# Tensor-engine instruction order, filler matmuls and waits from the last router logits to the start of the expert loop

A Trainium2 kernel in raw Bass, reviewed for correctness before it was run.

## The reference

~~~python
import jax
import jax.numpy as jnp
from jax import lax
import numpy as np
D_MODEL = 1024
BATCH = 1
SEQ = 256
DEPTH = 2
N_META = 16
LEAD = 128
PAD = LEAD - N_META
Q_BLOCK = 128
CHUNK = 64
EPS = 1e-6
NEG_INF = -1e30
MLA_HEADS = 8
MLA_Q_LORA = 256
MLA_KV_LORA = 128
MLA_NOPE = 64
MLA_ROPE = 32
MLA_V = 64
MLA_QK = MLA_NOPE + MLA_ROPE
MLA_VW = MLA_HEADS * MLA_V
ROPE_THETA = 10000.0
GLA_HEADS = 4
GLA_DK = 64
GLA_DV = 128
GLA_KW = GLA_HEADS * GLA_DK
GLA_VW = GLA_HEADS * GLA_DV
GLA_GATE_RANK = 16
GLA_GATE_NORM = 16.0
HGRN_HEADS = 4
HGRN_DK = 128
HGRN_DV = 128
HGRN_KW = HGRN_HEADS * HGRN_DK
HGRN_VW = HGRN_HEADS * HGRN_DV
N_BRANCH = 3
IN_SPLITS = (MLA_Q_LORA, MLA_KV_LORA, MLA_ROPE, GLA_KW, GLA_KW, GLA_VW, GLA_GATE_RANK, GLA_VW, HGRN_KW, HGRN_KW, HGRN_VW, HGRN_VW, N_BRANCH * D_MODEL)
IN_COLS = sum(IN_SPLITS)
D_FF = 2816
N_EXPERTS = 8
TOP_K = 2
D_EXPERT = 3584
MOE_BLOCK = 128
N_DENSE = (DEPTH + 1) // 2
N_MOE = DEPTH // 2
kernel_name = 'hybrid_mla_gla_hgrn2_moe_block'
def rmsnorm(x, g):
    xf = x.astype(jnp.float32)
    y = xf * lax.rsqrt(jnp.mean(xf * xf, axis=-1, keepdims=True) + EPS)
    return (y * g.astype(jnp.float32)).astype(x.dtype)
def rope(x, pos):
    half = x.shape[-1] // 2
    inv = ROPE_THETA ** (-jnp.arange(half, dtype=jnp.float32) / half)
    ang = pos.astype(jnp.float32)[:, None] * inv[None, :]
    cos = jnp.cos(ang)[None, :, None, :]
    sin = jnp.sin(ang)[None, :, None, :]
    xf = x.astype(jnp.float32)
    x1, x2 = xf[..., :half], xf[..., half:]
    return jnp.concatenate([x1 * cos - x2 * sin, x1 * sin + x2 * cos], axis=-1).astype(x.dtype)
def causal_block_attention(q, k, v):
    B, L, H, dq = q.shape
    padw = ((0, 0), (PAD, 0), (0, 0), (0, 0))
    qp, kp, vp = (jnp.pad(t, padw) for t in (q, k, v))
    Lp = L + PAD
    nb = Lp // Q_BLOCK
    key_pos = jnp.arange(Lp)
    key_ok = key_pos >= PAD
    q_blocks = qp.reshape(B, nb, Q_BLOCK, H, dq).transpose(1, 0, 2, 3, 4)
    scale = dq ** -0.5
    def attend(args):
        qb, i = args
        s = jnp.einsum('bqhd,bkhd->bhqk', qb, kp).astype(jnp.float32) * scale
        q_pos = i * Q_BLOCK + jnp.arange(Q_BLOCK)
        mask = (key_pos[None, :] <= q_pos[:, None]) & key_ok[None, :]
        p = jax.nn.softmax(jnp.where(mask, s, NEG_INF), axis=-1).astype(vp.dtype)
        return jnp.einsum('bhqk,bkhd->bqhd', p, vp)
    o = lax.map(attend, (q_blocks, jnp.arange(nb)))
    o = o.transpose(1, 0, 2, 3, 4).reshape(B, Lp, H, v.shape[-1])
    return o[:, PAD:]
def chunk_gated_linear_attention(q, k, v, log_g):
    dtype = v.dtype
    B, L, H, dk = q.shape
    dv = v.shape[-1]
    Lp = L + PAD
    N = Lp // CHUNK
    padw = ((0, 0), (PAD, 0), (0, 0), (0, 0))
    def to_chunks(t):
        return jnp.pad(t.astype(jnp.float32), padw).reshape(B, N, CHUNK, H, t.shape[-1])
    q, k, v, log_g = (to_chunks(t) for t in (q, k, v, log_g))
    b = jnp.cumsum(log_g, axis=2)
    b_ref = b[:, :, CHUNK // 2 - 1:CHUNK // 2]
    b_last = b[:, :, CHUNK - 1:CHUNK]
    causal = jnp.tril(jnp.ones((CHUNK, CHUNK), dtype=bool))
    a = jnp.einsum('bnihd,bnjhd->bnhij', q * jnp.exp(b - b_ref), k * jnp.exp(b_ref - b))
    a = jnp.where(causal, a, 0.0)
    o_intra = jnp.einsum('bnhij,bnjhv->bnihv', a, v)
    d_state = jnp.einsum('bnjhd,bnjhv->bnhdv', k * jnp.exp(b_last - b), v)
    decay = jnp.exp(b_last[:, :, 0])
    def step(S, inp):
        ds_n, dec_n = inp
        return dec_n[..., None] * S + ds_n, S
    _, s_prev = lax.scan(step, jnp.zeros((B, H, dk, dv), jnp.float32),
                         (jnp.moveaxis(d_state, 1, 0), jnp.moveaxis(decay, 1, 0)))
    s_prev = jnp.moveaxis(s_prev, 0, 1)
    o_inter = jnp.einsum('bnihd,bnhdv->bnihv', q * jnp.exp(b), s_prev)
    o = (o_intra + o_inter).reshape(B, Lp, H, dv)[:, PAD:]
    return o.astype(dtype)
def mla_branch(x_dq, x_dkv, x_kr, cq_norm, w_uq, ckv_norm, w_ukv, q_norm, k_norm):
    B, L, _ = x_dq.shape
    pos = jnp.arange(L, dtype=jnp.int32)
    q = (rmsnorm(x_dq, cq_norm) @ w_uq).reshape(B, L, MLA_HEADS, MLA_QK)
    kv = (rmsnorm(x_dkv, ckv_norm) @ w_ukv).reshape(B, L, MLA_HEADS, MLA_NOPE + MLA_V)
    k_rope = jnp.broadcast_to(x_kr[:, :, None, :], (B, L, MLA_HEADS, MLA_ROPE))
    k = jnp.concatenate([kv[..., :MLA_NOPE], k_rope], axis=-1)
    v = kv[..., MLA_NOPE:]
    q = rmsnorm(q, q_norm)
    k = rmsnorm(k, k_norm)
    q = jnp.concatenate([q[..., :MLA_NOPE], rope(q[..., MLA_NOPE:], pos)], axis=-1)
    k = jnp.concatenate([k[..., :MLA_NOPE], rope(k[..., MLA_NOPE:], pos)], axis=-1)
    return causal_block_attention(q, k, v).reshape(B, L, MLA_VW)
def gla_branch(x_q, x_k, x_v, x_gd, x_r, w_g2, b_g, o_norm):
    B, L, _ = x_q.shape
    log_g = jax.nn.log_sigmoid((x_gd @ w_g2 + b_g).astype(jnp.float32)) / GLA_GATE_NORM
    q = x_q.reshape(B, L, GLA_HEADS, GLA_DK) * (GLA_DK ** -0.5)
    k = x_k.reshape(B, L, GLA_HEADS, GLA_DK)
    v = x_v.reshape(B, L, GLA_HEADS, GLA_DV)
    o = chunk_gated_linear_attention(q, k, v, log_g.reshape(B, L, GLA_HEADS, GLA_DK))
    return rmsnorm(o, o_norm).reshape(B, L, GLA_VW) * jax.nn.silu(x_r)
def hgrn2_branch(x_q, x_f, x_i, x_g, lower_bound, o_norm):
    B, L, _ = x_q.shape
    f = lower_bound + (1.0 - lower_bound) * jax.nn.sigmoid(x_f.astype(jnp.float32))
    log_f = jnp.log(f)
    k = 1.0 - f
    q = jax.nn.silu(x_q)
    o = chunk_gated_linear_attention(q.reshape(B, L, HGRN_HEADS, HGRN_DK), k.reshape(B, L, HGRN_HEADS, HGRN_DK),
                                     x_i.reshape(B, L, HGRN_HEADS, HGRN_DV), log_f.reshape(B, L, HGRN_HEADS, HGRN_DK))
    return rmsnorm(o, o_norm).reshape(B, L, HGRN_VW) * jax.nn.silu(x_g)
def swiglu(u, w_gate, w_up, w_down):
    return (jax.nn.silu(u @ w_gate) * (u @ w_up)) @ w_down
def moe_swiglu(u, w_router, b_router, w_gate, w_up, w_down):
    B, L, D = u.shape
    T = B * L
    A = T * TOP_K
    xt = u.reshape(T, D)
    logits = (xt @ w_router + b_router).astype(jnp.float32)
    top_val, top_idx = lax.top_k(logits, TOP_K)
    gate = jax.nn.softmax(top_val, axis=-1)
    e_flat = top_idx.reshape(A)
    tok_flat = jnp.repeat(jnp.arange(T, dtype=jnp.int32), TOP_K)
    order = jnp.argsort(e_flat)
    e_sorted = e_flat[order]
    counts = jnp.bincount(e_flat, length=N_EXPERTS)
    start = jnp.cumsum(counts) - counts
    padded = (counts + MOE_BLOCK - 1) // MOE_BLOCK * MOE_BLOCK
    pend = jnp.cumsum(padded)
    pstart = pend - padded
    dest = pstart[e_sorted] + jnp.arange(A) - start[e_sorted]
    n_blocks = -(-A // MOE_BLOCK) + N_EXPERTS
    P = n_blocks * MOE_BLOCK
    slot_tok = jnp.zeros((P,), jnp.int32).at[dest].set(tok_flat[order])
    slot_w = jnp.zeros((P,), jnp.float32).at[dest].set(gate.reshape(A)[order])
    block_expert = jnp.minimum(jnp.searchsorted(pend, jnp.arange(n_blocks) * MOE_BLOCK, side='right'), N_EXPERTS - 1)
    def expert_block(args):
        tok, e = args
        xb = xt[tok]
        hb = jax.nn.silu(xb @ w_gate[e]) * (xb @ w_up[e])
        return hb @ w_down[e]
    y_slots = lax.map(expert_block, (slot_tok.reshape(n_blocks, MOE_BLOCK), block_expert))
    y_slots = y_slots.reshape(P, D) * slot_w[:, None].astype(u.dtype)
    return jnp.zeros((T, D), u.dtype).at[slot_tok].add(y_slots).reshape(B, L, D)
def setup_inputs(seed: int = 0) -> dict:
    key = jax.random.key(seed)
    keys = iter(jax.random.split(key, 40))
    f32 = jnp.float32
    def w(shape, fan_in):
        return jax.random.normal(next(keys), shape, f32) * (fan_in ** -0.5)
    def gain(shape):
        return 1.0 + 0.02 * jax.random.normal(next(keys), shape, f32)
    def small(shape, s):
        return s * jax.random.normal(next(keys), shape, f32)
    return {
        'x': jax.random.normal(next(keys), (BATCH, SEQ, D_MODEL), f32),
        'meta_tokens': small((N_META, D_MODEL), 1.0),
        'attn_norm': gain((DEPTH, D_MODEL)),
        'w_in': w((DEPTH, D_MODEL, IN_COLS), D_MODEL),
        'mla_cq_norm': gain((DEPTH, MLA_Q_LORA)),
        'w_mla_uq': w((DEPTH, MLA_Q_LORA, MLA_HEADS * MLA_QK), MLA_Q_LORA),
        'mla_ckv_norm': gain((DEPTH, MLA_KV_LORA)),
        'w_mla_ukv': w((DEPTH, MLA_KV_LORA, MLA_HEADS * (MLA_NOPE + MLA_V)), MLA_KV_LORA),
        'mla_q_norm': gain((DEPTH, MLA_QK)),
        'mla_k_norm': gain((DEPTH, MLA_QK)),
        'w_gla_g2': w((DEPTH, GLA_GATE_RANK, GLA_KW), GLA_GATE_RANK),
        'b_gla_g': small((DEPTH, GLA_KW), 0.1),
        'gla_o_norm': gain((DEPTH, GLA_DV)),
        'hgrn_lower_bounds': small((DEPTH, HGRN_KW), 0.1),
        'hgrn_o_norm': gain((DEPTH, HGRN_DV)),
        'w_mla_o': w((DEPTH, MLA_VW, D_MODEL), MLA_VW),
        'w_gla_o': w((DEPTH, GLA_VW, D_MODEL), GLA_VW),
        'w_hgrn_o': w((DEPTH, HGRN_VW, D_MODEL), HGRN_VW),
        'w_out': w((DEPTH, D_MODEL, D_MODEL), D_MODEL),
        'ffn_norm': gain((DEPTH, D_MODEL)),
        'w_ff_gate': w((N_DENSE, D_MODEL, D_FF), D_MODEL),
        'w_ff_up': w((N_DENSE, D_MODEL, D_FF), D_MODEL),
        'w_ff_down': w((N_DENSE, D_FF, D_MODEL), D_FF),
        'w_router': w((N_MOE, D_MODEL, N_EXPERTS), D_MODEL),
        'b_router': small((N_MOE, N_EXPERTS), 0.01),
        'w_exp_gate': w((N_MOE, N_EXPERTS, D_MODEL, D_EXPERT), D_MODEL),
        'w_exp_up': w((N_MOE, N_EXPERTS, D_MODEL, D_EXPERT), D_MODEL),
        'w_exp_down': w((N_MOE, N_EXPERTS, D_EXPERT, D_MODEL), D_EXPERT),
    }
def reference(x, meta_tokens, attn_norm, w_in, mla_cq_norm, w_mla_uq, mla_ckv_norm, w_mla_ukv, mla_q_norm, mla_k_norm,
              w_gla_g2, b_gla_g, gla_o_norm, hgrn_lower_bounds, hgrn_o_norm, w_mla_o, w_gla_o, w_hgrn_o, w_out,
              ffn_norm, w_ff_gate, w_ff_up, w_ff_down, w_router, b_router, w_exp_gate, w_exp_up, w_exp_down):
    B = x.shape[0]
    meta = jnp.broadcast_to(meta_tokens[None].astype(x.dtype), (B, N_META, D_MODEL))
    h = jnp.concatenate([meta, x], axis=1)
    L = h.shape[1]
    lbs = jax.nn.softmax(hgrn_lower_bounds.astype(jnp.float32), axis=0)
    lbs = jnp.cumsum(lbs, axis=0) - lbs[0]
    offsets = np.cumsum(IN_SPLITS)[:-1]
    for layer in range(DEPTH):
        u = rmsnorm(h, attn_norm[layer])
        (mla_dq, mla_dkv, mla_kr, gla_q, gla_k, gla_v, gla_gd, gla_r,
         hgrn_q, hgrn_f, hgrn_i, hgrn_g, gate_logits) = jnp.split(u @ w_in[layer], offsets, axis=-1)
        o_mla = mla_branch(mla_dq, mla_dkv, mla_kr, mla_cq_norm[layer], w_mla_uq[layer], mla_ckv_norm[layer],
                           w_mla_ukv[layer], mla_q_norm[layer], mla_k_norm[layer])
        o_gla = gla_branch(gla_q, gla_k, gla_v, gla_gd, gla_r, w_gla_g2[layer], b_gla_g[layer], gla_o_norm[layer])
        o_hgrn = hgrn2_branch(hgrn_q, hgrn_f, hgrn_i, hgrn_g, lbs[layer], hgrn_o_norm[layer])
        gates = jax.nn.sigmoid(gate_logits).reshape(B, L, N_BRANCH, D_MODEL)
        mixed = (gates[:, :, 0] * (o_mla @ w_mla_o[layer])
                 + gates[:, :, 1] * (o_gla @ w_gla_o[layer])
                 + gates[:, :, 2] * (o_hgrn @ w_hgrn_o[layer]))
        h = h + mixed @ w_out[layer]
        u = rmsnorm(h, ffn_norm[layer])
        if layer % 2 == 0:
            i = layer // 2
            h = h + swiglu(u, w_ff_gate[i], w_ff_up[i], w_ff_down[i])
        else:
            i = layer // 2
            h = h + moe_swiglu(u, w_router[i], b_router[i], w_exp_gate[i], w_exp_up[i], w_exp_down[i])
    return h[:, N_META:]
_drawn_inputs = setup_inputs
def setup_inputs(seed=0):
    import zlib
    import numpy as np
    out = dict(_drawn_inputs(seed))
    spreads = {}
    factors = {'mla_cq_norm': 8.0,
     'mla_ckv_norm': 4.665,
     'mla_q_norm': 6.479,
     'mla_k_norm': 8.0,
     'hgrn_lower_bounds': 16.973,
     'hgrn_o_norm': 3.103,
     'gla_o_norm': 3.77,
     'b_router': 23.187}
    for name, (base, spread) in spreads.items():
        noise = np.random.default_rng([zlib.crc32(name.encode()), seed]).standard_normal(out[name].shape)
        drawn = base * np.exp(spread * noise) if base else spread * noise
        out[name] = jnp.asarray(drawn.astype(out[name].dtype))
    for name, factor in factors.items():
        out[name] = (out[name] * factor).astype(out[name].dtype)
    return out
~~~

## The kernel before

This version passed the check below.

Parts that the change does not touch are left out, as marked.

~~~python
from contextlib import ExitStack
import concourse.bass as bass
import numpy as np
from concourse import mybir
F32, F32R, I32 = mybir.dt.float32, mybir.dt.float32r, mybir.dt.int32
ALU = mybir.AluOpType
ACT = mybir.ActivationFunctionType
AX = mybir.AxisListType
P = 128
D = 1024
KD = D // P
META = 16
SEQ = 256
T = META + SEQ
DEPTH = 2
EPS = 1e-6
NEG = -1e30
GUARD = 40.0
HEADS, NOPE, ROPE, VDIM = 8, 64, 32, 64
QK = NOPE + ROPE
CH = 64
NCH = 5
LP = NCH * CH
OFF = CH - META
GLA_DK = 64
FF = 2816
NF = FF // P
NE = 8
DE = 3584
SWAP = np.roll(np.arange(ROPE), ROPE // 2)
COL = dict(dq=0, dkv=256, kr=384, gq=416, gk=672, gv=928, gd=1440, r=1456,
           hq=1968, hf=2480, hi=2992, hg=3504, gate=4016)
BLOCKS = ((0, META), (META, P), (META + P, P))
RAW, HI, LOOK, LOOK_LO = 6, 4, 3, 2
MRAW = 14
AHEAD = 2
ROWS = 32
N_T = 3
HALVES = (2, 3)
CAPS = tuple(ROWS * n for n in HALVES)
CAP = ROWS * N_T
PAIR_CAP = sum(CAPS)
FIRST_T = (0, HALVES[0])
TILES = sum(HALVES)
NQ = P // ROWS
MAX_PAIRS = 8
DQ = D // NQ
STRIPS = ((0, 1024), (1024, 1024), (2048, 1024), (3072, 512))
WIDE = STRIPS[:-1]
BOTH = 2
HALF_P = P // 2
N_DN = DE // P // 2
# ... lines 53 to 61 left out
GATE_UP, GATE_END, UP_END = expert_order()
GU = len(GATE_UP)
ITEM = GU + N_DN
PAIR = 2 * ITEM
SCATTER_AT = 2
GATHER_AT = 12
TURNED_AT = 16
LOOP_SLOT = 16
MORE = (-1, 64, 128, 192, 1e9), (0, 64, 96, 160, 224)
FEW = (1, 1, 1, 1, 0), (1, -1, 1, 1, 1)
MANY = (0, 0, 0, 0, 0), (0, 1, 0, 0, 0)
STEPS = len(FEW[0])
# ... lines 74 to 86 left out
PCOL = {}
# ... lines 88 to 94 left out
NPAR = param_columns()
# ... lines 96 to 178 left out
LATE = dict(ss=(0, 1), vm=(1, 0), qk=(0, 1), nrm=(0, 1), sc=(2, 1), rc=(1, 0), pt=(1, 1), pv=(0, 1),
# ... lines 180 to 211 left out
def bass_hybrid_trunk(nc, A, out):
    jobs, shares = build_schedule()
    NG = len(jobs)
# ... lines 215 to 230 left out
    PE_PART = {"ss", "vm", "qk", "nrm", "sc", "pt", "pv", "gz", "vt", "kt", "ds", "a", "o", "n"}
    ACT_PART = {"ss", "vm", "qk", "nrm", "sc", "rc", "pt", "ot", "gz", "pre", "scan", "mul1", "mul2", "vt", "kt",
                "o"}
    DVE_PART = {"ss", "qk", "ks", "nrm", "sc", "rc", "pt", "pv", "ot", "gz", "scan", "mul1", "mul2", "mul3", "kt",
# ... lines 235 to 237 left out
    MLA_NAMES = {"ss", "vm", "qk", "ks", "nrm", "sc", "rc", "pt", "pv", "ot"}
# ... lines 239 to 246 left out
    ORDER = {1: 0, 2: 1, 0: 2}
# ... lines 248 to 251 left out
    with ExitStack() as ctx:
        def sb(name, shape, dt=F32, c=ctx):
            return c.enter_context(nc.sbuf_tensor(name, shape, dt))
        def sem(name):
            return ctx.enter_context(nc.semaphore(name))
        bank = [ctx.enter_context(nc.psum_tensor(f"bank{i}", [P, 512], F32)) for i in range(8)]
        hT = sb("hT", [P, KD, T])
        mixed = sb("mixed", [P, KD, T])
        rr = sb("rr", [P, T])
        C = sb("C", [P, A["consts"].shape[1]])
# ... lines 262 to 283 left out
        UH = sb("UH", [P, KD, T], F32R, mix)
        UL = sb("UL", [P, KD, T], F32R, mix)
        ez = sb("ez", [P, 2, T], c=mix)
        tok = ExitStack()
        OH = sb("OH", [P, 4, T], F32R, tok)
        OL = sb("OL", [P, 4, T], F32R, tok)
        Q, K, G, B, X, QE, KE = (sb(n, [P, 2, LP], c=tok) for n in ("Q", "K", "G", "B", "X", "QE", "KE"))
# ... lines 291 to 293 left out
        VT = sb("VT", [P, 4, T], c=tok)
        V = sb("V", [P, 2, 512], c=tok)
        V0 = sb("V0", [P, 512], c=tok)
        KLT = sb("KLT", [P, 4, 256], c=tok)
        S = sb("S", [P, 4, 4, P], c=tok)
        AT = sb("AT", [P, 2, 3 * P], c=tok)
        AT_RT = sb("AT_RT", [P, 2, T], c=tok)
# ... lines 301 to 303 left out
        O = sb("O", [P, 2, 4, T], c=tok)
# ... lines 305 to 321 left out
        OT = sb("OT", [P, 4, T], c=tok)
        tok.close()
        dense = ExitStack()
        HH = sb("HH", [P, NF, T], F32R, dense)
        HL = sb("HL", [P, NF, T], F32R, dense)
        XH = sb("XH", [P, KD, T], F32R, dense)
        XL = sb("XL", [P, KD, T], F32R, dense)
# ... lines 329 to 356 left out
        MC = sb("MC", [P, A["moe_consts"].shape[1]])
# ... lines 358 to 363 left out
        slot_rows = nc.dram_tensor("slot_rows", (P, 8), F32, kind="Internal").ap()
# ... lines 365 to 386 left out
        router_landed = sem("router_landed")
        moe_const, turned_u, turned_h = sem("moe_const"), sem("turned_u"), sem("turned_h")
        u_whole, u_hi, u_split = sem("u_whole"), sem("u_hi"), sem("u_split")
        utok_made, acc_loaded = sem("utok_made"), sem("acc_loaded")
        logits_ready, router_diff, router_exp = sem("logits_ready"), sem("router_diff"), sem("router_exp")
        chosen, ranked, items_ready = sem("chosen"), sem("ranked"), sem("items_ready")
# ... lines 393 to 397 left out
        scattered, added, last_scattered, last_added = (
            sem("scattered"), sem("added"), sem("last_scattered"), sem("last_added"))
        x_gathered, x_front, x_back = sem("x_gathered"), sem("x_front"), sem("x_back")
        chunk_done, sg_made, h_made, h_turned = sem("chunk_done"), sem("sg_made"), sem("h_made"), sem("h_turned")
        y_made = sem("y_made")
# ... lines 403 to 438 left out
        def _(sp):
            def load_chunk(e, k):
                sp.dma_start(chunk[k % MRAW][:], expert_chunk(e, k)).then_inc(mlanded[k % MRAW], 16)
            def first_chunks(g):
                last_wo = J(DEPTH - 1, "wo", 3)
                if g == NG - AHEAD - 1:
                    sp.wait_ge(stream_done, last_wo["part"] + last_wo["parts"])
                    sp.wait_ge(mix_done, 16 * DEPTH)
                    sp.dma_start(MC[:], A["moe_consts"]).then_inc(moe_const, 16)
                if NG - AHEAD - 1 <= g < NG - 1:
                    load_chunk(0, g - (NG - AHEAD - 1))
            for n in range(KD // 2):
                sp.dma_start(hT[:, 2 * n:2 * n + 2, :], A["tokens"][:, 2 * n:2 * n + 2, :]).then_inc(x_landed[n], 16)
            sp.dma_start(par[:], A["params"]).then_inc(par_landed, 16)
            for g, (layer, kind, i) in enumerate(jobs):
# ... lines 454 to 523 left out
        def _(act):
            st = Steps(act, act_step)
            A_ = nc.scalar.activation
# ... lines 527 to 534 left out
            def square(phase, m):
                if phase == 0:
                    act.wait_ge(x_landed[m // 2], 16)
                else:
                    drained(act, norm_after[phase] + m)
                A_(gt[:, m, :], hT[:, m, :], ACT.Square).then_inc(norm_sq, 1)
            def raw_hi(m):
                drained(act, norm_after[1] + m)
                A_(XH[:, m, :], hT[:, m, :], ACT.Copy,
                   scale=par[:, 0, PCOL["ffn"] + m:PCOL["ffn"] + m + 1]).then_inc(x_hi, 1)
            def root(phase):
# ... lines 546 to 564 left out
            def evacuate(g):
# ... lines 566 to 587 left out
                elif kind == "fg":
                    x = ez[:, j["silu"] % 2, c]
                    drained(act, o)
                    A_(x, x, ACT.Silu).then_inc(fg_silu, 1)
                elif kind in ("q", "r", "hg"):
                    if j["silu"] >= 2:
                        act.wait_ge(silu_done, j["silu"] - 1)
                    sigmoid(ez[:, j["silu"] % 2, c], ps, exp_made, (logit_read, j["exp"] + 1))
                elif kind == "gate":
                    b, m = divmod(i, 8)
# ... lines 598 to 667 left out
            def la(unit, name, i):
                scale = 1.0 / 16 if unit % 3 == 0 else 1.0
                layer = unit // 3
                L = bank[6 + i % 2]
# ... lines 672 to 728 left out
            phase = 1
            for g in range(NG):
                if g + LOOK < NG:
                    split_hi(g + LOOK)
                if g in norm_before:
# ... lines 734 to 767 left out
            for half in range(2):
                act.wait_ge(turned_h, half + 1)
                A_(acc[:, 0, half * 512:(half + 1) * 512], bank[2 + half][:], ACT.Copy).then_inc(acc_loaded, 1)
            act.wait_ge(x_gathered, 1)
            A_(xt[:, 0:HALVES[0], 0:4, :], bank[4][:, 0:4 * CAPS[0]].rearrange("p (k t r) -> p t k r", k=4, r=ROWS),
               ACT.Copy).then_inc(x_front, 1)
            for half in range(2):
                act.wait_ge(turned_h, half + 3)
                A_(acc[:, 1, half * 512:(half + 1) * 512], bank[6 + half][:], ACT.Copy).then_inc(acc_loaded, 1)
            act.wait_ge(count_ready, 2)
            n_pairs = act.value_load(nit_i[0:1, 0:1], min_val=1, max_val=MAX_PAIRS)
            act.sem_inc(sg_made, 1)
            act.preload_act_table_set("silu_and_others")
            with nc.Fori(0, n_pairs, engines=bass.OrderedEngineSet([act.engine]), hint_back_edge=True) as i:
                for h, tiles in enumerate(HALVES):
                    t0 = FIRST_T[h]
                    for k in range(ITEM):
                        if h == 0 and k in (GATHER_AT, GU):
# ... lines 786 to 788 left out
                            A_(xt[:, a:b, 0:4, :], bank[6][:, 0:4 * ROWS * (b - a)].rearrange(
                                "p (k t r) -> p t k r", k=4, r=ROWS), ACT.Copy).then_inc(x_front, 1)
                        if k in GATE_END:
                            s_ = GATE_END.index(k)
# ... lines 793 to 806 left out
        def _(dve):
            st = Steps(dve, dve_step)
            E = nc.vector
            TT, TS, STT, CP = E.tensor_tensor, E.tensor_scalar, E.scalar_tensor_tensor, E.tensor_copy
# ... lines 811 to 817 left out
            def norm(phase, gain):
                dve.wait_ge(norm_r, phase + 1)
                for k in range(KD + 2):
                    if k < KD:
                        STT(mixed[:, k, :], hT[:, k, :], gain[:, k:k + 1], rr[:], ALU.mult, ALU.mult).then_inc(u_whole, 1)
                    if k >= 2:
                        m = k - 2
# ... lines 825 to 843 left out
            def evacuate(g):
# ... lines 845 to 898 left out
                elif kind in ("wout", "fd"):
                    m = i if kind == "wout" else i // 3
                    dve.wait_ge(stream_done, j["part"] + 1)
                    TT(hT[:, m, c], hT[:, m, c], ps, ALU.add).then_inc(free, 1)
                    if kind == "wout" and layer == DEPTH - 1:
                        drained(dve, o)
                        TS(mixed[:, m, c], hT[:, m, c], gains[-1][:, m:m + 1], None, ALU.mult).then_inc(u_whole, 1)
                elif kind == "fg":
                    dve.wait_ge(stream_done, j["part"] + 1)
                    if i == 0:
                        dve.wait_ge(norm_r, 2)
                    if i >= 2:
                        dve.wait_ge(silu_done, j["silu"] - 1)
                    TT(ez[:, j["silu"] % 2, :], ps, rr[:], ALU.mult).then_inc(free, 1)
                elif kind == "fu":
                    dve.wait_ge(stream_done, j["part"] + 1)
                    st.wait()
                    x = ez[:, j["silu"] % 2, :]
                    TT(x, x, ps, ALU.mult).then_inc(free, 1)
                    drained(dve, o)
# ... lines 919 to 921 left out
            def raw_lo(m):
                dve.wait_ge(x_hi, m + 1)
                STT(XL[:, m, :], hT[:, m, :], par[:, 0, PCOL["ffn"] + m:PCOL["ffn"] + m + 1],
                    XH[:, m, :].bitcast(F32), ALU.mult, ALU.subtract).then_inc(x_ready, 1)
            def finish(g):
# ... lines 927 to 930 left out
                if kind == "fg":
                    x = ez[:, j["silu"] % 2, :]
                    dve.wait_ge(fg_silu, i + 1)
                    st(TT(x, x, rr[:], ALU.mult))
# ... lines 935 to 949 left out
                elif kind == "q":
                    dve.wait_ge(exp_made, j["exp"] + 1)
                    drained(dve, o)
                    x = Q[:, i % 2, OFF:LP]
                    TT(x, ez[:, j["silu"] % 2, :], x, ALU.mult).then_inc(silu_done, 1)
                elif kind in ("r", "hg"):
                    dve.wait_ge(exp_made, j["exp"] + 1)
                    drained(dve, o)
                    x = ez[:, j["silu"] % 2, c]
                    st(TT(x, x, O[:, 0 if kind == "r" else 1, i, c], ALU.mult))
                    st.wait()
# ... lines 961 to 1040 left out
            def la(unit, name, i):
                layer, u = divmod(unit, 3)
                L = bank[6 + i % 2]
# ... lines 1044 to 1127 left out
                elif name == "n":
# ... lines 1129 to 1131 left out
                    TS(where[:, asks(layer):], L[:, asks(layer):T], g, None, ALU.mult).then_inc(la_dve, 1)
            E.memset(ez[:], 0.0).then_inc(zero_made, 1)
            st(E.memset(guard[:], GUARD))
            E.memset(eps[:], EPS).then_inc(zeroed, 1)
            zero_pads()
            for m in range(1, KD, 2):
                dve.wait_ge(x_landed[m // 2], 16)
                st(TT(gt[:, m, :], hT[:, m, :], hT[:, m, :], ALU.mult))
                dve.wait_ge(norm_sq, squares_of_act(0, m - 1))
                st.wait()
# ... lines 1142 to 1167 left out
            phase = 1
            for g in range(NG):
                if g in ff_start:
                    raw_lo(KD - 1)
                if g + LOOK_LO < NG:
                    split_lo(g + LOOK_LO)
                if g in norm_before:
# ... lines 1175 to 1190 left out
            R = lambda n: rt[:, n, :, :]
# ... lines 1192 to 1318 left out
            st.wait()
            dve.wait_ge(acc_loaded, 4)
            dve.wait_ge(count_ready, 2)
            n_pairs = dve.value_load(nit_i[0:1, 0:1], min_val=1, max_val=MAX_PAIRS)
# ... lines 1323 to 1396 left out
        def _(pe):
            MM, TR = pe.matmul, pe.transpose
# ... lines 1399 to 1460 left out
            def mla(layer, name, i):
# ... lines 1462 to 1488 left out
                elif name == "nrm":
# ... lines 1490 to 1492 left out
                    M = Ma if p else Mb
# ... lines 1494 to 1500 left out
                    pe.wait_ge(mla_dve, N(layer, "nrm", i, "dve"))
                    q_, k_ = qk[:, p, 0, :], qk[:, p, 1, :]
                    MM(Ma[:, 0:272], q_[:, 144:272], k_, start=True, stop=True)
                    ins = MM(Ma[:, 272:416], q_[:, 16:144], k_[:, 0:144], start=True, stop=True)
                    if asks(layer) == 0:
                        ins = MM(Ma[:, 416:432], q_[:, 0:P], k_[:, 0:16], start=True, stop=True)
                    ins.then_inc(mla_psum, 1)
                elif name == "pt":
                    pe.wait_ge(mla_act, N(layer, "rc", i, "act"))
                    TR(Mb[:, 0:128], pr[:, p, 288:416], ident)
                    TR(Mb[:, 128:256], pr[:, p, 16:144], ident)
                    TR(Mb[:, 256:384], pr[:, p, 144:272], ident)
                    TR(Ma[:, 144:272], pr[:, p, 0:P], ident)
                    ins = TR(Ma[:, 16:144], pr[:, p, 272:272 + P], ident)
                    if asks(layer) == 0:
                        ins = TR(Ma[0:META, 0:16], pr[0:META, p, 416:432], ident[0:META, 0:META])
                    ins.then_inc(mla_psum, 1)
                elif name == "pv":
                    pe.wait_ge(mla_act, N(layer, "pt", i, "act"))
                    pe.wait_ge(mla_dve, N(layer, "pt", i, "dve"))
                    for b, (lo_, keys) in enumerate(((asks(layer), ptm), (META, ptf), (META + P, ptf))):
                        for q in range(2):
                            c = slice((i - 1 + q) * VDIM, (i + q) * VDIM)
                            w_ = (slice(asks(layer), T), slice(0, 256), slice(256, 384))[b]
                            ins = MM(bank[2][VDIM * q:VDIM * q + VDIM, lo_:T], vtok[:, b, c], keys[:, q, w_],
                                     start=b == 0, stop=b == 2)
                    ins.then_inc(mla_psum, 1)
            def la(unit, name, i):
                layer, u = divmod(unit, 3)
                L = bank[6 + i % 2]
                nh = heads_of(unit)
                if name == "gz":
                    drained(pe, J(layer, "gd", 0)["out"])
                    pe.wait_ge(small_landed, 48 * (layer + 1))
                    if layer:
                        pe.wait_ge(la_dve, N(unit - 1, "n", 1, "dve"))
                    for t in range(2):
                        ins = MM(bank[6 + t][:, 0:T], wg2[:, t * P:(t + 1) * P], gdT[:], start=True, stop=True)
                    ins.then_inc(la_psum, 1)
                elif name == "vt":
                    if i == 0:
                        o = J(layer, "v", 3 if u == 0 else 5 + 2 * (u - 1))["out"]
                        drained(pe, o)
                        drained(pe, o - 1)
                    if i == 2:
                        pe.wait_ge(la_act, N(unit, "vt", 0, "act"))
                    elif u == 0:
                        pe.wait_ge(la_dve, N(unit, "gz", 0, "dve"))
                    else:
                        pe.wait_ge(la_dve, N(unit - 1, "n", heads_of(unit - 1) - 2 + i, "dve"))
                    c0 = BLOCKS[i][0]
                    for h in range(nh):
                        ins = TR(L[:, h * P:(h + 1) * P], VT[:, h, c0:c0 + P], ident)
                    ins.then_inc(la_psum, 1)
                elif name == "kt":
                    pe.wait_ge(la_act, N(unit, "vt", 2 - i, "act"))
                    pe.wait_ge(la_dve, N(unit, "mul3", 0, "dve"))
                    for lo_ in (OFF, CH) if i == 0 else (3 * CH,):
                        for t in range(2):
                            c0 = (t + 2 * (lo_ == CH)) * P
                            ins = TR(L[:, c0:c0 + P], K[:, t, lo_:lo_ + P], ident)
                    ins.then_inc(la_psum, 1)
                elif name == "ds":
                    if u == 1:
                        pe.wait_ge(la_act, N(unit, "kt", 1, "act"))
                        pe.wait_ge(la_dve, N(unit, "mul3", 0, "dve"))
                    else:
                        pe.wait_ge(la_dve, N(unit, "kt", 1, "dve"))
                    pe.wait_ge(la_act, N(unit, "vt", 2, "act"))
                    where = [(2 * i, 0, 64), (2 * i + 1, 64, 128)] if u == 0 else [(i, 0, 128)]
                    for c in range(4):
                        for h, a, b in where:
                            v = V[:, (c - 1) // 2, h * P:(h + 1) * P] if c else V0[:, h * P:(h + 1) * P]
                            ins = MM(L[a:b, c * P:(c + 1) * P], KLT[:, c, i * P + a:i * P + b], v,
                                     start=True, stop=True)
                    ins.then_inc(la_psum, 1)
                elif name == "a":
                    if i < 2:
                        pe.wait_ge(la_dve, N(unit, "ds", 1, "dve"))
                    else:
                        pe.wait_ge(la_dve, N(unit, "n", i - 2, "dve"))
                    t, a, b = (i // 2, 64 * (i % 2), 64 * (i % 2) + 64) if u == 0 else (i, 0, P)
                    for n in range(2):
                        c = slice(CH + n * P, CH + (n + 1) * P)
                        ins = MM(L[:, n * P:(n + 1) * P], KE[a:b, t, c], QE[a:b, t, c], start=True, stop=True)
                    if asks(layer) == 0:
                        ins = MM(L[:, 256:272], KE[a:b, t, OFF:OFF + P], QE[a:b, t, OFF:CH], start=True, stop=True)
                    ins.then_inc(la_psum, 1)
                elif name == "o":
                    pe.wait_ge(la_dve, N(unit, "a", i, "dve"))
                    t = i // 2 if u == 0 else i
                    h = slice(i * P, (i + 1) * P)
                    if asks(layer) == 0:
                        MM(L[:, 256:384], AT[:, i % 2, 256:384], V0[:, h], start=True, stop=True)
                    for n in range(2):
                        MM(L[:, n * P:(n + 1) * P], AT[:, i % 2, n * P:(n + 1) * P], V[:, n, h], start=n == 0, stop=False,
                           skip_group_check=True)
                    for n in range(2):
                        for half in range(2):
                            c = 1 + 2 * n + half
                            ins = MM(L[half * CH:(half + 1) * CH, n * P:(n + 1) * P], Q[:, t, c * CH:(c + 1) * CH],
                                     S[:, c - 1, i, :], start=False, stop=True, skip_group_check=True)
                    ins.then_inc(la_psum, 1)
                elif name == "n":
                    pe.wait_ge(la_dve, N(unit, "o", i, "dve"))
                    for c0, n in ((META, 0), (META + P, 1)):
                        ins = TR(L[:, c0:c0 + P], ob[:, i % 2, n * P:(n + 1) * P], ident)
                    if asks(layer) == 0:
                        ins = TR(L[:, 0:META], ob[0:META, i % 2, 256:384], ident[0:META, 0:META])
                    ins.then_inc(la_psum, 1)
            def keep_busy(n):
                for _ in range(n):
                    MM(bank[3][:, 0:T], ez[:, 0, 0:P], ez[:, 0, :], start=True, stop=True)
            pe.wait_ge(zero_made, 1)
            keep_busy(4)
            pe.wait_ge(ones_landed, 16)
            pe.wait_ge(zeroed, 1)
            norm(0)
            keep_busy(2)
            def logits(k):
                pe.wait_ge(u_whole, KD * whole_before[len(norm_before) + 1] + k + 1)
                for b in range(2):
                    ins = MM(bank[4 + b][:, 0:NE], mixed[:, k, META + b * P:META + (b + 1) * P], wr[:, k, :],
                             start=k == 0, stop=k == KD - 1)
                return ins
            pe.wait_ge(const_landed, 16)
            phase = 1
            for g in range(NG):
                if g in norm_before and g not in ff_start:
                    norm(phase)
                    phase += 1
                for half in range(2):
                    stream(g, half)
                    if g in ff_start and half == 0:
                        norm(phase)
                        phase += 1
                    for s in shares["pe"].get(2 * g + half, ()):
                        if s[1] in PE_PART:
                            (mla if s[1] in MLA_NAMES else la)(*s)
                if NG - 6 <= g < NG - 2:
                    if g == NG - 6:
                        pe.wait_ge(router_landed, 32)
                    logits(g - NG + 6)
            pe.wait_ge(sq_added, (KD - 2) * phase)
            for b in range(2):
                MM(bank[2 + b][:, 0:1], gt[:, 0, META + b * P:META + (b + 1) * P], ones[:, 0:1], start=True, stop=False)
            for k in (4, 5):
                logits(k)
            pe.wait_ge(norm_sq, squares_of_act(phase, KD - 1))
            for b in range(2):
                ins = MM(bank[2 + b][:, 0:1], gt[:, KD - 1, META + b * P:META + (b + 1) * P], ones[:, 0:1],
                         start=False, stop=True)
            ins.then_inc(norm_sum, 1)
            logits(6)
            logits(7).then_inc(logits_ready, 1)
            def turn_tokens(src, first, b, done):
                for half in range(2):
                    for k in range(4):
                        ins = TR(bank[first + half][:, k * P:(k + 1) * P],
                                 src[:, 4 * half + k, META + b * P:META + (b + 1) * P], ident)
                    ins.then_inc(done, 1)
            drained(pe, last_out)
            turn_tokens(mixed, 0, 0, turned_u)
            turn_tokens(mixed, 6, 1, turned_u)
            pe.wait_ge(norm_r, phase + 1)
            turn_tokens(hT, 2, 0, turned_h)
            pe.wait_ge(chosen, 1)
            pe.wait_ge(moe_const, 16)
            cs = rt[:, 6, :, :]
            MM(bank[5][:, 0:8], tri, cs[:, 0, :], start=True, stop=True)
            for c0, last_w in ((8, tri), (16, ones)):
                MM(bank[5][:, c0:c0 + 8], ones, cs[:, 0, :], start=True, stop=False)
                ins = MM(bank[5][:, c0:c0 + 8], last_w, cs[:, 1, :], start=False, stop=True)
            ins.then_inc(ranked, 1)
            def gather(bank0, h):
                cap = CAPS[h]
                for half in range(2):
                    for k in range(4):
                        for b in range(2):
                            c0 = (4 * half + k) * P
                            ins = MM(bank[bank0 + half][:, k * cap:(k + 1) * cap], utok[:, b, c0:c0 + P],
                                     sel[h][:, b, :], start=b == 0, stop=b == 1)
                    ins.then_inc(x_gathered, 1)
            def scatter(bank0, b, tiles):
                for t in tiles:
                    for q in range(NQ):
                        rows = slice(q * ROWS, (q + 1) * ROWS)
                        ins = MM(bank[bank0 + q][:, b * DQ:(b + 1) * DQ], turned_w[rows, t, b * P:(b + 1) * P],
                                 ysb[rows, t, :], start=t == 0, stop=t == TILES - 1)
                return ins
            pe.wait_ge(utok_made, 4)
            pe.wait_ge(sel_made, 1)
            pe.wait_ge(ranks_read, 1)
            gather(4, 0)
            turn_tokens(hT, 6, 1, turned_h)
            pe.wait_ge(x_front, 1)
            pe.wait_ge(acc_loaded, 4)
            pe.wait_ge(count_ready, 2)
            n_pairs = pe.value_load(nit_i[0:1, 0:1], min_val=1, max_val=MAX_PAIRS)
            with nc.Fori(0, n_pairs, engines=bass.OrderedEngineSet([pe.engine]), hint_back_edge=True,
                         head_slot={pe.engine: LOOP_SLOT}) as i:
                for h, tiles in enumerate(HALVES):
                    done = 2 * len(STRIPS)
                    for k in range(ITEM):
                        kk = h * ITEM + k
                        if h == 0 and k == SCATTER_AT:
                            pe.wait_ge(turned_w_made, i + 1)
                            pe.wait_ge(y_made, i * 2 + 1)
                            pe.wait_ge(x_back, i * 2 + 1)
                            for b in range(2):
                                ins = scatter(4, b, range(TILES))
                            ins.then_inc(scattered, 1)
                        if h == 0 and k in (GATHER_AT, GU):
                            n = int(k == GU)
                            pe.wait_ge(sel_made, i * 2 + (n + 2))
                            if n == 0:
                                pe.wait_ge(added, i + 2)
                            else:
                                pe.wait_ge(x_front, i * 2 + 2)
                                pe.wait_ge(x_back, i * 2 + 2)
                            gather(6, 1 - n)
                        if h == 1 and k == GU:
                            pe.wait_ge(y_made, i * 2 + 2)
                        pe.wait_ge(mlanded[k % MRAW], i * (PAIR // MRAW * 16) + (kk // MRAW + 1) * 16)
                        w_ = chunk[k % MRAW]
                        if k < GU:
                            s_, which, kt0 = GATE_UP[k]
                            b_ = 2 if which == 1 else 0
                            if k == 0:
                                pe.wait_ge(x_front, i * 2 + (h + 1))
                                pe.wait_ge(h_made, i * done + (h * len(STRIPS) + 1))
                            if k == 2:
                                pe.wait_ge(x_back, i * 2 + (h + 1))
                            if kt0 == 0:
                                pe.wait_ge(h_made if which == 1 else sg_made, i * done + (h * len(STRIPS) + s_ + 1))
                            for r in range(2):
                                for t in range(tiles):
                                    for q in range(NQ):
                                        ins = MM(bank[b_ + t // 2][q * ROWS:(q + 1) * ROWS, t % 2 * DQ:(t % 2 + 1) * DQ],
                                                 xt[:, FIRST_T[h] + t, kt0 + r, :],
                                                 w_[:, (r * NQ + q) * DQ:(r * NQ + q + 1) * DQ],
                                                 start=kt0 + r == 0 and t % 2 == 0, stop=kt0 + r == KD - 1,
                                                 skip_group_check=t < 2)
                        else:
                            d = k - GU
                            for r in range(2):
                                f = 2 * d + r
                                s_, j = h_block(f)
                                if j == 0:
                                    pe.wait_ge(h_turned, i * done + (h * len(STRIPS) + s_ + 2))
                                for t in range(tiles):
                                    at = turned_at(s_, t, j, tiles)
                                    for q in range(NQ):
                                        ins = MM(bank[4 + t // 2][q * ROWS:(q + 1) * ROWS, t % 2 * DQ:(t % 2 + 1) * DQ],
                                                 turned_hs[:, at:at + ROWS],
                                                 w_[:, (r * NQ + q) * DQ:(r * NQ + q + 1) * DQ],
                                                 start=f == 0 and t % 2 == 0, stop=f == DE // P - 1,
                                                 skip_group_check=t < 2)
                        ins.then_inc(chunk_done, 1)
            pe.wait_ge(turned_w_made, n_pairs + 1)
            pe.wait_ge(x_front, n_pairs * 2 + 1)
            pe.wait_ge(x_back, n_pairs * 2 + 1)
            scatter(0, 0, range(HALVES[0]))
            pe.wait_ge(y_made, n_pairs * 2 + 1)
            scatter(0, 0, range(HALVES[0], TILES)).then_inc(last_scattered, 1)
            scatter(4, 1, range(TILES)).then_inc(last_scattered, 1)
CONSTS = [("ident", P), ("ones", P), ("cos", T), ("smask", 432), ("cmask", P),
          ("reset", LP), ("pair", P)]
MOE_CONSTS = [("iota", P), ("tri", P), ("more", STEPS * NE), ("sizes", 2 * STEPS * NE), ("twice", NE),
              ("items", NE), ("rows", 8)]
def constants():
    c = {n: np.zeros((P, w), np.float32) for n, w in CONSTS}
    p = np.arange(P)
    c["ident"][p, p] = 1
    c["ones"][:] = 1
    half = ROPE // 2
    inv = np.float32(10000.0) ** (-np.arange(half, dtype=np.float32) / np.float32(half))
    ang = np.arange(T, dtype=np.float32)[None, :] * inv[:, None].astype(np.float32)
    c["cos"][NOPE:QK] = np.concatenate([np.cos(ang)] * 2)
    c["cos"][QK:P] = np.concatenate([-np.sin(ang), np.sin(ang)])
    for c0, q0, n in ((0, META + P, T), (T, META, META + P), (T + META + P, 0, META)):
        c["smask"][:, c0:c0 + n] = np.where(np.arange(n)[None, :] <= q0 + p[:, None], 0, NEG)
    j, i = np.arange(CH)[:, None], np.arange(CH)[None, :]
    c["cmask"][0:CH, 0:CH] = j <= i
    c["cmask"][CH:P, CH:P] = j <= i
    c["pair"][:] = p[:, None] // NOPE == p[None, :] // NOPE
    c["reset"][:] = (np.arange(LP) % CH != 0)[None, :]
    out = np.concatenate([c[n] for n, _ in CONSTS], 1).astype(np.float32)
    first = np.arange(NE) > 0
    table = lambda rows: np.tile(np.stack([np.asarray(r, np.float32)[first.astype(int)] for r in zip(*rows)]).reshape(1, -1),
                                 (P, 1))
    m = dict(iota=np.tile(p[None, :], (P, 1)), tri=p[:, None] < p[None, :], more=table(MORE),
             sizes=np.concatenate([table(FEW), table(MANY)], 1), twice=np.tile(2 * np.arange(NE)[None, :], (P, 1)),
             items=np.tile(np.arange(NE)[None, :], (P, 1)), rows=np.zeros((P, 8)))
    m["rows"][:, 0:TILES] = p[:, None] % ROWS + ROWS * np.arange(TILES)[None, :] - PAIR_CAP
    moe = np.concatenate([m[n] for n, _ in MOE_CONSTS], 1).astype(np.float32)
    return out, moe
WEIGHTS = ["w_gla_g2", "w_router", "b_router"]
def expert_chunks(a):
    out = np.empty((NE, ITEM, P, 2048), np.float32)
    of_h = np.concatenate([hidden_row(b) for b in range(DE // P)])
    gu = [np.asarray(a[n])[0].reshape(NE, KD, P, DE) for n in ("w_exp_gate", "w_exp_up")]
    for k, (s, which, kt) in enumerate(GATE_UP):
        c0, w = STRIPS[s]
        for n, m in enumerate((0, 1) if which == BOTH else (which,)):
            part = gu[m][:, kt:kt + 2, :, c0:c0 + w].transpose(0, 2, 1, 3)
            out[:, k].reshape(NE, P, 2, 1024)[:, :, :, n * w:(n + 1) * w] = part
    dn = np.asarray(a["w_exp_down"])[0][:, of_h].reshape(NE, N_DN, 2, P, D)
    out[:, GU:] = dn.transpose(0, 1, 3, 2, 4).reshape(NE, N_DN, P, 2048)
    return out
def lay_out(a):
    ins = {n: np.ascontiguousarray(a[n]) for n in WEIGHTS + []}
    tokens = np.concatenate([np.asarray(a["meta_tokens"]), np.asarray(a["x"])[0]], 0)
    ins["tokens"] = np.ascontiguousarray(tokens.T.reshape(KD, P, T).transpose(1, 0, 2))
    par = np.zeros((P, DEPTH, NPAR), np.float32)
    src = dict(attn="attn_norm", ffn="ffn_norm", cq="mla_cq_norm", ckv="mla_ckv_norm", qn="mla_q_norm",
               kn="mla_k_norm", bg="b_gla_g", glao="gla_o_norm", hgrno="hgrn_o_norm", lb="hgrn_lower_bounds")
# ... lines 1818 to 1839 left out
def kernel(**inputs):
# ... lines 1841 to 1844 left out
    A = {n[3:]: nc.dram_tensor(n, a.shape, mybir.dt.from_np(a.dtype), kind="ExternalInput").ap()
         for n, a in arrays.items()}
    out = nc.dram_tensor("out", (1, SEQ, D), F32, kind="ExternalOutput").ap()
# ... lines 1848 to 1850 left out
~~~

## The change

The change tightens the tensor engine's path from the last output projection into the expert loop. One more router-logit step moves into the streaming loop, so less work is left after the final job. Filler matmuls keep the array's clock up while the vector engine builds the selection matrices. The loop count is loaded before the second residual transpose, and the wait for the accumulator copies moves into the loop, to the point where the scatter first needs those banks.

~~~diff
--- before.py
+++ after.py
@@ -1607,11 +1607,11 @@
                         ins = TR(L[:, c0:c0 + P], ob[:, i % 2, n * P:(n + 1) * P], ident)
                     if asks(layer) == 0:
                         ins = TR(L[:, 0:META], ob[0:META, i % 2, 256:384], ident[0:META, 0:META])
                     ins.then_inc(la_psum, 1)
-            def keep_busy(n):
+            def keep_busy(n, b=3):
                 for _ in range(n):
-                    MM(bank[3][:, 0:T], ez[:, 0, 0:P], ez[:, 0, :], start=True, stop=True)
+                    MM(bank[b][:, 0:T], ez[:, 0, 0:P], ez[:, 0, :], start=True, stop=True)
             pe.wait_ge(zero_made, 1)
             keep_busy(4)
             pe.wait_ge(ones_landed, 16)
             pe.wait_ge(zeroed, 1)
@@ -1636,17 +1636,16 @@
                         phase += 1
                     for s in shares["pe"].get(2 * g + half, ()):
                         if s[1] in PE_PART:
                             (mla if s[1] in MLA_NAMES else la)(*s)
-                if NG - 6 <= g < NG - 2:
+                if NG - 6 <= g < NG - 1:
                     if g == NG - 6:
                         pe.wait_ge(router_landed, 32)
                     logits(g - NG + 6)
             pe.wait_ge(sq_added, (KD - 2) * phase)
             for b in range(2):
                 MM(bank[2 + b][:, 0:1], gt[:, 0, META + b * P:META + (b + 1) * P], ones[:, 0:1], start=True, stop=False)
-            for k in (4, 5):
-                logits(k)
+            logits(5)
             pe.wait_ge(norm_sq, squares_of_act(phase, KD - 1))
             for b in range(2):
                 ins = MM(bank[2 + b][:, 0:1], gt[:, KD - 1, META + b * P:META + (b + 1) * P], ones[:, 0:1],
                          start=False, stop=True)
@@ -1688,23 +1687,23 @@
                         ins = MM(bank[bank0 + q][:, b * DQ:(b + 1) * DQ], turned_w[rows, t, b * P:(b + 1) * P],
                                  ysb[rows, t, :], start=t == 0, stop=t == TILES - 1)
                 return ins
             pe.wait_ge(utok_made, 4)
+            keep_busy(3, 0)
             pe.wait_ge(sel_made, 1)
             pe.wait_ge(ranks_read, 1)
             gather(4, 0)
-            turn_tokens(hT, 6, 1, turned_h)
-            pe.wait_ge(x_front, 1)
-            pe.wait_ge(acc_loaded, 4)
             pe.wait_ge(count_ready, 2)
             n_pairs = pe.value_load(nit_i[0:1, 0:1], min_val=1, max_val=MAX_PAIRS)
+            turn_tokens(hT, 6, 1, turned_h)
             with nc.Fori(0, n_pairs, engines=bass.OrderedEngineSet([pe.engine]), hint_back_edge=True,
                          head_slot={pe.engine: LOOP_SLOT}) as i:
                 for h, tiles in enumerate(HALVES):
                     done = 2 * len(STRIPS)
                     for k in range(ITEM):
                         kk = h * ITEM + k
                         if h == 0 and k == SCATTER_AT:
+                            pe.wait_ge(acc_loaded, 4)
                             pe.wait_ge(turned_w_made, i + 1)
                             pe.wait_ge(y_made, i * 2 + 1)
                             pe.wait_ge(x_back, i * 2 + 1)
                             for b in range(2):
~~~

## The check

The check is the build for the chip, then a run in the instruction-level simulator with its race detector on. The run must end, and the outputs must be finite and agree with the reference within bounds. The ways it can end:

A. it passes
B. a data race: two accesses to the same memory (SBUF, PSUM or DRAM) that nothing orders, a PSUM bank conflict among them
C. a semaphore race: a wait that different increments can meet, or an increment or clear that is not ordered with a wait and can change what the wait sees
D. deadlock or hang: instructions wait on each other for ever, whether the build finds the cycle, the simulator stops, or the run times out
E. NaN or inf turns up in an output or on the way
F. wrong values: finite, but they differ from the reference by more than the check allows
G. a read of memory that was never written or still holds another tile's data, or an access out of bounds
H. the build refuses the kernel: no space, an operand or instruction that the hardware rules do not allow, or a check of the builder such as low-precision accumulation
I. the chip stops the program with an error

## The review, before the run

**1. Operand of the new filler matmuls (least trusted).** `keep_busy(3, 0)` reads `ez[:, 0, 0:P]` and `ez[:, 0, :]` in the MoE prologue. `ez` is allocated with `c=mix`, next to `UH` and `UL`, and it is a scratch buffer of the trunk jobs (`q`, `r`, `hg`, `fg`, `fu`). All earlier `keep_busy` calls run at kernel start, behind `zero_made`.

A separate `mix` stack makes sense only if it closes before the MoE tensors are allocated. Size points the same way:
- The 14 `chunk` buffers hold 2048 fp32 each, 8 KiB per partition, so 112 KiB.
- `acc`, `utok`, `xt`, `ysb`, `turned_w` and `turned_hs` add several tens of KiB.
- `hT`, `mixed`, `rr` and `C` take about 24 KiB.
- The Trainium skill's SBUF page gives about 208 KiB usable per partition, so trunk storage must be reused.

SP already waits on `mix_done` before it loads `MC` and the first chunks, which fits such reuse.

The bytes of `ez` therefore very likely belong to an MoE tensor by then. The outcome depends on which one:
- `utok`: no race, because `utok_made` is waited for just before.
- `MC`: no race, through `moe_const`.
- `xt`: safe, because it is written only after `x_gathered`, which PE raises later.
- `chunk[k]`: a race. The first expert's loads are prefetched in this period, and PE takes `mlanded[...]` only inside the loop.
- `acc[:, 0]`: a race. ACT fills `acc[:, 0]` after `turned_h` 1 and 2, and PE now takes `acc_loaded` only at `SCATTER_AT`.
- Router scratch, `sel`, or a zeroed `ysb`: a race with the engine that writes it.

By size, chunks cover most of the region. The allocation lines are not shown, so the exact neighbour is unproven. The filler's result is discarded, so the risk is in the read rather than a wrong sum.

**2. Bank 0 as filler target.** Its last readers are the `utok` copies of `turn_tokens(mixed, 0, 0, turned_u)`. `pe.wait_ge(utok_made, 4)` covers all four. The next writer is PE itself at loop k=0, with `start` true for `t % 2 == 0`. Safe.

**3. `acc_loaded` moved to k == 2.**
- Banks 6 and 7 hold the second `hT` transpose. Their next writer is `scatter(4, ...)`, directly after the moved wait.
- Banks 2 and 3 hold the first `hT` transpose. They are rewritten when `which == 1`. The existing `x_back` wait at k=2 implies that the first gate strip takes kt0 = 0, 2, 4, 6 at k = 0..3. The up matmuls then start at k=4 or later, after the wait.
- k=0 and k=1 write only banks 0 and 1. ACT gives exactly four increments, 2 + 2, so later trips pass at once. Safe.

**4. Dropped `x_front` wait.** At i=0, h=0, k=0 the loop waits `x_front >= 1` before reading `xt` at kt 0..3. `x_back >= 1` comes at k=2, before banks 4 and 5 are scattered over. Safe.

**5. Loop count before the transpose.** PE waits `count_ready >= 2` before raising `turned_h` 3 and 4. A deadlock needs a `count_ready` increment that depends on `acc_loaded` 3 or 4. DVE itself waits `acc_loaded, 4` and then `count_ready, 2`, and ACT raises no count between. Any DVE count increment should precede the acc wait. ACT needs `x_gathered` before it reaches `turned_h` 3. Probably safe; the elided DVE lines leave a small doubt.

**6. `logits(4)` at g = NG-2.** The eight `wout` jobs are NG-8..NG-1, so job NG-2 is m=6 and u_whole for m=4 is needed. That is the same lag of two as for k=0..3. Order stays 0..7 with one start and one stop. Banks 4 and 5 already hold the open group from NG-6, so nothing else uses them. `logits(5)` still precedes the norm's second half. Safe.

**7. Banks 4 and 5 and numerics.** `gather(4, 0)` still follows `ranks_read` and `sel_made`. The order of real arithmetic is unchanged.

Chances: A 0.36, B 0.52, C 0.02, D 0.04, E 0.01, F 0.01, G 0.02, H 0.01, I 0.01.

Forecast: B.

## The result

The version failed with a data race.

~~~text
RaceCondition: Single-core race (core 0)
READ(ez) without proper synchronization with prior op WRITE(top) which is Activation instruction #1012, but this READ is only synchronized with Activation instructions through #1011.
Prior Instruction I-3995 : ACT Activation wait:S[router_diff]>=1 out=[dt.float32@top_set+2:[[8, 128], [4, 2]]] in=[dt.float32@top_set+2:[[8, 128], [4, 2]], 0, 1, 0] func=ActivationFunctionType.Exp  update:S[router_exp]++1
Current Instruction I-13559 :  PE Matmult wait:S[utok_made]>=4 out=[dt.float32@bank0_set:[[512, 128], [1, 272]]] in=[dt.float32@ez_set:[[544, 128], [1, 272]], dt.float32@ez_set:[[544, 128], [1, 128]]] start_tensor_calc=True stop_tensor_calc=True tile_size=(128, 128) tile_position=(0, 0) 
~~~

## The repair

A later version passed the same check. Against the failing version:

~~~diff
--- before.py
+++ after.py
@@ -1602,21 +1602,21 @@
                                      S[:, c - 1, i, :], start=False, stop=True, skip_group_check=True)
                     ins.then_inc(la_psum, 1)
                 elif name == "n":
                     pe.wait_ge(la_dve, N(unit, "o", i, "dve"))
                     for c0, n in ((META, 0), (META + P, 1)):
                         ins = TR(L[:, c0:c0 + P], ob[:, i % 2, n * P:(n + 1) * P], ident)
                     if asks(layer) == 0:
                         ins = TR(L[:, 0:META], ob[0:META, i % 2, 256:384], ident[0:META, 0:META])
                     ins.then_inc(la_psum, 1)
-            def keep_busy(n, b=3):
+            def keep_busy(n):
                 for _ in range(n):
-                    MM(bank[b][:, 0:T], ez[:, 0, 0:P], ez[:, 0, :], start=True, stop=True)
+                    MM(bank[3][:, 0:T], ez[:, 0, 0:P], ez[:, 0, :], start=True, stop=True)
             pe.wait_ge(zero_made, 1)
             keep_busy(4)
             pe.wait_ge(ones_landed, 16)
             pe.wait_ge(zeroed, 1)
             norm(0)
             keep_busy(2)
             def logits(k):
                 pe.wait_ge(u_whole, KD * whole_before[len(norm_before) + 1] + k + 1)
                 for b in range(2):
@@ -1682,19 +1682,20 @@
                     ins.then_inc(x_gathered, 1)
             def scatter(bank0, b, tiles):
                 for t in tiles:
                     for q in range(NQ):
                         rows = slice(q * ROWS, (q + 1) * ROWS)
                         ins = MM(bank[bank0 + q][:, b * DQ:(b + 1) * DQ], turned_w[rows, t, b * P:(b + 1) * P],
                                  ysb[rows, t, :], start=t == 0, stop=t == TILES - 1)
                 return ins
             pe.wait_ge(utok_made, 4)
-            keep_busy(3, 0)
+            for _ in range(3):
+                MM(bank[0][:, 0:T], ident, C[:, 0:T], start=True, stop=True)
             pe.wait_ge(sel_made, 1)
             pe.wait_ge(ranks_read, 1)
             gather(4, 0)
             pe.wait_ge(count_ready, 2)
             n_pairs = pe.value_load(nit_i[0:1, 0:1], min_val=1, max_val=MAX_PAIRS)
             turn_tokens(hT, 6, 1, turned_h)
             with nc.Fori(0, n_pairs, engines=bass.OrderedEngineSet([pe.engine]), hint_back_edge=True,
                          head_slot={pe.engine: LOOP_SLOT}) as i:
                 for h, tiles in enumerate(HALVES):
~~~

## Which parts matter

Each of these was run through the same check:

- only the part of the repair at lines 1691 to 1691 (from `keep_busy(3, 0)`) of the failing version: passed the check

## Why

The fault is the added line `keep_busy(3, 0)`, placed after `pe.wait_ge(utok_made, 4)`. Its matmuls read `ez[:, 0, 0:P]` and `ez[:, 0, :]`. At that point in the program the bytes of `ez` belong to another tensor.

`ez` is allocated with `ez = sb("ez", [P, 2, T], c=mix)`. It is therefore storage of the trunk, on the `mix` stack with `UH` and `UL`. The tool pairs `READ(ez)` with `WRITE(top)`, two names for overlapping bytes, so `top` was given space that `ez` had held. The earlier calls of `keep_busy` run at kernel start, behind `zero_made`, while `ez` is live and zeroed.

The order of events follows from the message:
- ACT runs an `Exp` on `top` in place. It waits on `router_diff` and raises `router_exp`. It touches two elements per partition, in steps of four, starting at element 2.
- PE's first filler matmul carries only `wait:S[utok_made]>=4`. By then PE has also passed `pe.wait_ge(chosen, 1)` and `pe.wait_ge(moe_const, 16)`.
- All the waits that PE has taken so far order it only after ACT instructions through #1011. The `Exp` is #1012, one instruction beyond. No wait that PE has taken implies `router_exp`, so the filler may read before, during or after the write.

That `chosen` does not cover the `Exp` fits the router's arithmetic: choosing and ranking experts needs the logits, while the exponential is needed only for the gate weights. The code that raises `chosen` is left out, so this is an inference.

The repair replaces the call with `MM(bank[0][:, 0:T], ident, C[:, 0:T], start=True, stop=True)`, three times. `C` is allocated by `sb("C", ...)` with the default stack `ctx`, so no later tensor reuses it. PE waited on `ones_landed` at kernel start and on `const_landed` before the streaming loop. `ident` is not defined in the lines shown; the order of `CONSTS` suggests a slice of `C`. The filler now reads constants that no line shown overwrites, so the repair is a cure and not only a silenced check. It adds no wait, and the filler keeps its place and its output bank.

The run of parts decides which lines matter: the replacement at line 1691 alone passed. Taking the argument `b=3` out of `keep_busy` has nothing to do with the fault. The rest of the original change is present in the passing version: `logits(4)` moved into the stream, the moved `acc_loaded` wait, the dropped `x_front` wait before the loop, and the earlier `value_load`. None of it fails this check.

The evidence leaves some things open. The tool names one conflict, so other tensors may also lie under the 272 columns read. Whether moving the filler below `sel_made` and `ranks_read` would have ordered it after the `Exp` is not run.

## On a chip

No wrong result on a chip is shown, and the code suggests none. The filler's product in bank 0 is discarded, because the first gate matmuls of the loop, one in each quadrant, start a new group there and, by the Trainium skill's PSUM page, a starting matmul clears the written bits of its bank and quadrants and overwrites. The access is still truly unordered, and it could corrupt results if anything used that product.

## The review in hindsight

The forecast was right, and for the right cause. The step that decided it was reading `c=mix` at the allocation of `ez` and setting it against the new late call, with size and `mix_done` as support for reuse.

The list of possible neighbours included "Router scratch, `sel`, or a zeroed `ysb`: a race with the engine that writes it", and `top`, written by the router's `Exp`, belongs to that entry. The review leaned instead towards the weight buffers: "By size, chunks cover most of the region". The tool reported a tensor of eight floats per partition. The allocation lines that would have settled this are left out, so it is no fault of reading.

The items called safe on the banks, the moved waits and the loop count agree with the run: all of that code is in the version that passed. The small doubt about a deadlock over `count_ready` is closed by the same run.

## What to carry to other kernels

When a helper that reads a scratch tensor is called from a new place, check the lifetime of its operands there, not only the output it writes. Here the output bank was free, while the operand's bytes had passed to another tensor. Filler whose result is thrown away still makes reads that must be ordered against every writer of those bytes. Operands allocated for the whole kernel, such as loaded constants, are not reused by a later tensor; check that the engine has already waited for their load and that nothing rewrites them.
